# A change to a kernel

A Trainium2 kernel in Tile for eight cores. Each change is traced through the code before it is run; then its result is given, and at the end why.

## The inputs

From the reference program:

~~~python
D_MODEL = 2048
BATCH = 1
SEQ = 512
DEPTH = 1
GRID_W = 64
HEAD_DIM = 128
N_Q_HEADS = 8
N_KV_HEADS = 2
Q_PER_KV = N_Q_HEADS // N_KV_HEADS
ATTN_W = N_Q_HEADS * HEAD_DIM
KV_W = N_KV_HEADS * HEAD_DIM
ROPE_THETA = 10000.0
Q_BLOCK = 128
HYENA_W = D_MODEL - ATTN_W
HYENA_GROUPS = 8
HYENA_ORDER = 2
SHORT_TAPS = 3
FILTER_EMB = 33
FILTER_HIDDEN = 64
DECAY_TARGET = 1e-2
FAST_DECAY_PCT = 0.3
SLOW_DECAY_PCT = 1.5
IN_W = (HYENA_ORDER + 1) * HYENA_W + ATTN_W + 2 * KV_W + 2 * D_MODEL
D_FF = -(-8 * D_MODEL // (3 * 256)) * 256
EPS = 1e-6
kernel_name = "hybrid_hyena_gqa_gated_encoder"
_drawn_inputs = setup_float32
def setup_float32(seed: int = 0) -> dict:
    key = jax.random.key(0)
    ks = jax.random.split(key, 32)
    f32 = jnp.float32
    def dense(k, shape, fan_in):
        return jax.random.normal(k, (DEPTH,) + shape, f32) * (fan_in ** -0.5)
    def gain(k, n):
        return 1.0 + 0.05 * jax.random.normal(k, (DEPTH, n), f32)
    def small(k, shape):
        return 0.01 * jax.random.normal(k, (DEPTH,) + shape, f32)
    return {
        "x": jax.random.normal(ks[0], (BATCH, SEQ, D_MODEL), f32),
        "mix_norm_g": gain(ks[1], D_MODEL),
        "w_in": dense(ks[2], (D_MODEL, IN_W), D_MODEL),
        "b_gate": small(ks[3], (2 * D_MODEL,)),
        "hy_conv_w": dense(ks[4], (SHORT_TAPS, (HYENA_ORDER + 1) * HYENA_W), SHORT_TAPS),
        "hy_conv_b": small(ks[5], ((HYENA_ORDER + 1) * HYENA_W,)),
        "flt_w1": dense(ks[6], (FILTER_EMB, FILTER_HIDDEN), FILTER_EMB),
        "flt_b1": small(ks[7], (FILTER_HIDDEN,)),
        "flt_w2": dense(ks[8], (FILTER_HIDDEN, FILTER_HIDDEN), FILTER_HIDDEN),
        "flt_b2": small(ks[9], (FILTER_HIDDEN,)),
        "flt_w3": dense(ks[10], (FILTER_HIDDEN, FILTER_HIDDEN), FILTER_HIDDEN),
        "flt_b3": small(ks[11], (FILTER_HIDDEN,)),
        "flt_w4": dense(ks[12], (FILTER_HIDDEN, 2 * HYENA_W), FILTER_HIDDEN),
        "flt_freq": gain(ks[13], FILTER_HIDDEN),
        "hy_bias": jax.random.normal(ks[14], (DEPTH, HYENA_W), f32),
        "q_norm_g": gain(ks[15], HEAD_DIM),
        "k_norm_g": gain(ks[16], HEAD_DIM),
        "w_br_hyena": dense(ks[17], (HYENA_W, D_MODEL), HYENA_W),
        "w_br_attn": dense(ks[18], (ATTN_W, D_MODEL), ATTN_W),
        "w_out": dense(ks[19], (D_MODEL, D_MODEL), D_MODEL),
        "ffn_norm_g": gain(ks[20], D_MODEL),
        "w_ffn_gate": dense(ks[21], (D_MODEL, D_FF), D_MODEL),
        "w_ffn_up": dense(ks[22], (D_MODEL, D_FF), D_MODEL),
        "w_ffn_down": dense(ks[23], (D_FF, D_MODEL), D_FF),
    }
def setup_float32(seed=0):
    import zlib
    import numpy as np
    out = dict(_drawn_inputs(seed))
    spreads = {}
    factors = {'b_gate': 22.102,
     'hy_conv_b': 6.436,
     'flt_b1': 8.0,
     'flt_b2': 8.0,
     'flt_b3': 8.0,
     'flt_freq': 8.0,
     'q_norm_g': 8.0,
     'k_norm_g': 8.0}
    for name, (base, spread) in spreads.items():
        noise = np.random.default_rng([zlib.crc32(name.encode()), seed]).standard_normal(out[name].shape)
        drawn = base * np.exp(spread * noise) if base else spread * noise
        out[name] = __import__('jax').numpy.asarray(drawn.astype(out[name].dtype))
    for name, factor in factors.items():
        out[name] = (out[name] * factor).astype(out[name].dtype)
    return out
def setup_inputs():
    return {k: jnp.asarray(v).astype(jnp.bfloat16) for k, v in setup_float32(0).items()}
~~~

## The kernel

This version passes the check below.

~~~python
import contextlib
import math
import numpy as np
import ml_dtypes
import concourse.bass as bass
from concourse import mybir
BF = mybir.dt.bfloat16
FH = mybir.dt.float16
F32 = mybir.dt.float32
ACT = mybir.ActivationFunctionType
OP = mybir.AluOpType
AX = mybir.AxisListType
ALL8 = ("core_a", "core_b", "hbm")
EPS = 1e-6
def input_shard_spec():
    return {
        "x": (None, ALL8, None),
        "w_br_hyena": (None, None, ALL8),
        "w_br_attn": (None, None, ALL8),
        "w_out": (None, None, ALL8),
        "w_ffn_gate": (None, None, ALL8),
        "w_ffn_up": (None, None, ALL8),
        "w_ffn_down": (None, None, ALL8),
        "ffn_norm_g": (None, ALL8),
        "hy_bias": (None, ALL8),
    }
def _tables():
    n = 512
    f = np.arange(n) + 0.5
    t = np.arange(n)
    fl = f[:256]
    perm = np.concatenate([np.arange(0, n, 2), np.arange(1, n, 2)])
    w4 = 2 * np.pi * np.outer(perm + 0.5, fl) / 1024.0
    wk = 2 * np.pi * np.outer(perm, fl) / 1024.0
    def mat(a):
        q = a.shape[0] // 128
        return a.reshape(q, 128, -1).transpose(1, 0, 2).reshape(128, -1)
    dft = np.stack(
        [mat(np.cos(w4)), mat(np.sin(w4)), mat(np.cos(w4.T)), mat(np.sin(w4.T)), mat(np.cos(wk)), mat(np.sin(wk))], axis=1
    )
    dft = np.ascontiguousarray(dft).astype(ml_dtypes.bfloat16)
    pos = np.arange(n, dtype=np.float64)
    tt = pos / (n - 1)
    fb = np.linspace(1e-4, 15, 16)
    ang = (2.0 * math.pi * pos / n)[:, None] * fb[None, :]
    z = np.concatenate([tt[:, None], np.cos(ang), -np.sin(ang)], axis=-1)
    zT = np.ascontiguousarray(z.T).astype(np.float32)
    maxd = math.log(1e-2) / 0.3
    mind = math.log(1e-2) / 1.5
    deltas = np.abs(np.linspace(mind, maxd, 1024))
    dec = np.exp(-tt[:, None] * deltas[None, :])
    decb = dec.copy()
    decb[0] = 0.0
    d2 = np.stack([dec, decb], axis=1)
    d2 = d2[perm].reshape(4, 128, 2, 8, 128).transpose(3, 1, 0, 2, 4)
    d2 = np.ascontiguousarray(d2).astype(ml_dtypes.bfloat16)
    inv = 10000.0 ** (-np.arange(0, 64, 2) / 64.0)
    row = np.repeat(np.arange(8), 64)
    col = np.tile(np.arange(64), 8)
    ar = row[:, None] * inv[None]
    ac = col[:, None] * inv[None]
    C = np.concatenate([np.cos(ar), np.cos(ar), np.cos(ac), np.cos(ac)], -1)
    S = np.concatenate([-np.sin(ar), np.sin(ar), -np.sin(ac), np.sin(ac)], -1)
    rope = np.stack([C.reshape(4, 128, 128).transpose(1, 0, 2), S.reshape(4, 128, 128).transpose(1, 0, 2)], axis=1)
    tab = np.concatenate([np.eye(128), rope.reshape(128, -1)], axis=1)
    tab = np.ascontiguousarray(tab).astype(np.float16)
    return dft, zT, d2, tab
def kernel(tc, ins, outs):
    nc = tc.nc
    V, S, G, T = nc.vector, nc.scalar, nc.gpsimd, nc.tensor
    out = outs[0]
    pid = nc.partition_id()
    dft_np, zT_np, dec_np, tab_np = _tables()
    dft_d = nc.inline_tensor(dft_np, name="dft_tab")
    zT_d = nc.inline_tensor(zT_np, name="z_tab")
    dec_d = nc.inline_tensor(dec_np, name="dec_tab")
    tab_d = nc.inline_tensor(tab_np, name="half_tab")
    x = ins["x"][0]
    w_in = ins["w_in"][0]
    GR = [list(range(8))]
    es = contextlib.ExitStack()
    with es:
        P = es.enter_context(tc.sbuf_pool(name="persist", bufs=1))
        psM = es.enter_context(tc.psum_pool(name="psM", bufs=4))
        psA = es.enter_context(tc.psum_pool(name="psA", bufs=4))
        xgE = [P.tile([128, 8, 2, 256], BF, name=f"xgE{h}") for h in range(2)]
        ssE = [P.tile([128, 8, 2], F32, name=f"ssE{h}") for h in range(2)]
        tab = P.tile([128, 1152], FH, name="tab")
        idh = tab[:, 0:128]
        rope = tab[:, 128:1152].rearrange("p (m t d) -> p m t d", m=2, t=4)
        idf = P.tile([128, 128], F32, name="idf")
        idb = P.tile([128, 128], BF, name="idb")
        ones_b = P.tile([128, 1], BF, name="ones_b")
        ones_w = P.tile([128, 128], BF, name="ones_w")
        xoT = P.tile([128, 8, 2, 64], BF, name="xoT")
        colf = P.tile([128, 19], F32, name="colf")
        bg = P.tile([128, 4], F32, name="bg")
        cw = colf[:, 0:9].rearrange("p (j g) -> p g j", j=3)
        cb = colf[:, 9:12]
        hb = colf[:, 16:17]
        gf = colf[:, 17:19]
        cc = es.enter_context(contextlib.ExitStack())
        A = cc.enter_context(tc.sbuf_pool(name="phase1", bufs=1))
        hT = A.tile([128, 4, 8, 64, 4], FH, name="hT")
        stE = A.tile([128, 8, 1], F32, name="stE")
        wkv = A.tile([128, 16, 64], BF, name="wkv")
        sA = A.tile([128, 16, 256], BF, name="sA")
        sB = A.tile([128, 16, 256], BF, name="sB")
        wq = sB[:, :, 128:256]
        wh = [sB[:, :, 0:128], sA[:, :, 128:256], sA[:, :, 0:128]]
        wg = [A.tile([128, 16, 256], BF, name=f"wg{g}") for g in range(2)]
        dft = A.tile([128, 4, 1024], BF, name="dft")
        kvr = A.tile([128, 4, 64], FH, name="kvr")
        wbh = A.tile([128, 8, 256], BF, name="wbh")
        wba = A.tile([128, 8, 256], BF, name="wba")
        wo = A.tile([128, 16, 256], BF, name="wo")
        yhE = A.tile([128, 8, 512], BF, name="yhE")
        yaE = A.tile([128, 8, 512], BF, name="yaE")
        mE = [A.tile([128, 8, 2, 256], BF, name=f"mE{h}") for h in range(2)]
        thg = A.tile([128, 4, 512], BF, name="thg")
        yh = A.tile([128, 512], BF, name="yh")
        ya = A.tile([128, 512], BF, name="ya")
        qs = A.tile([128, 4, 128], FH, name="qs")
        qsq = A.tile([128, 4], F32, name="qsq")
        mo = [A.tile([128, 2, 256], BF, name=f"mo{h}") for h in range(2)]
        kvE = A.tile([128, 8, 4, 64], FH, name="kvE")
        h3E = A.tile([64, 8, 64], BF, name="h3E")
        colx = contextlib.ExitStack()
        col = colx.enter_context(
            tc.collective(
                replica_groups=GR,
                shared_outs=[xoT[:], hT[:], stE[:], h3E[:], kvE[:], yhE[:], yaE[:], mE[0][:], mE[1][:], xgE[0][:], xgE[1][:], ssE[0][:], ssE[1][:]],
                sems=20,
            )
        )
        def gather(c, dst, src, sem, pat="R p f -> S p R f", wait=True, kw="repeat"):
            inc = c.remote_dma_broadcast_einops(dst, src, remote_sem=sem, **{kw: pat})
            if wait:
                c.wait_inc(sem, inc, acquire=[dst])
            return inc
        Wp = tc.sbuf_pool(name="work", bufs=1, reuse_waits="tile")
        W = Wp.__enter__()
        xw = W.tile([128, 1024], BF, name="f0")
        sqj = A.tile([128, 1024], BF, name="Rb")
        hw = W.tile([128, 4, 64, 4], FH, name="f2")
        hx = W.tile([128, 8, 2, 64], BF, name="pr")
        def hk(i):
            return i // 4, i % 4, (i % 2) * 8 + (i // 4) * 2 + (i % 4) // 2
        def hmm(out_, w, i):
            a, kk, k = hk(i)
            T.matmul(out_, w[:, k], hT[:, a].rearrange("p r t k -> p k (r t)")[:, kk], start=i == 0, stop=i == 15)
        def hst(out_, w, i, tt):
            a, kk, k = hk(i)
            T.matmul(out_, hT[:, a].rearrange("p r t k -> p k (r t)")[:, kk, tt * 128 : tt * 128 + 128], w[:, k], start=i == 0 and tt == 0, stop=i == 15 and tt == 3)
        def wcols(lo, n):
            return w_in[:, bass.ds(lo, n)].rearrange("(k p) c -> p k c", p=128)
        ET = mybir.EngineType
        es.enter_context(
            tc.manual_schedule(engines={ET.SP, ET.Pool, ET.Activation, ET.DVE, ET.PE})
        )
        pw = P.tile([128, 4], F32, name="pw")
        gx = A.tile([16, 128], BF, name="gx")
        zT = A.tile([33, 64], F32, name="zT")
        w1b = A.tile([33, 64], BF, name="w1b")
        w23b = A.tile([64, 2, 64], BF, name="w23b")
        w4b = A.tile([64, 2, 128], BF, name="w4b")
        fv = A.tile([64, 4], BF, name="fv")
        gqk = A.tile([128, 2, 128], BF, name="gqk")
        gsw = A.tile([128, 2, 128], BF, name="gsw")
        rt = A.tile([128, 2, 2, 4, 128], FH, name="rt")
        rows = A.tile([19, 128], BF, name="rows")
        dec = A.tile([128, 4, 2, 128], BF, name="dec")
        flight = []
        def sp(dst, src, window=3):
            if len(flight) >= window:
                nc.sync.keepalive_nop([nc.sync.lower_ap(flight[-window])])
            nc.sync.dma_start(dst, src)
            flight.append(dst)
        def halves(dst, src, n, window=3):
            sp(dst[:, 0 : n // 2], src[:, 0 : n // 2], window)
            sp(dst[:, n // 2 : n], src[:, n // 2 : n], window)
        G.memset(idb[:], 0.0)
        G.affine_select(
            out=idb[:], in_=idb[:], compare_op=OP.not_equal, fill=1.0, base=0, pattern=[[-1, 128]], channel_multiplier=1
        )
        G.memset(pw[:], -0.5)
        S.dma_start(gx[:], ins["mix_norm_g"][0].rearrange("(k p) -> k p", p=128))
        nc.sync.dma_start(xw[:], x.rearrange("t (h f) -> (t h) f", h=2))
        sp(wq, wcols(3072 + pid * 128, 128))
        G.memset(ones_b[:], 1.0)
        G.memset(ones_w[:], 1.0)
        gxf = A.tile([128, 16], F32, name="gxf")
        w1 = A.tile([33, 64], F32, name="w1")
        w23 = A.tile([64, 2, 64], F32, name="w23")
        fvf = A.tile([64, 4], F32, name="fvf")
        fsc = A.tile([64, 1], F32, name="fsc")
        st = A.tile([128, 1], F32, name="st")
        r1 = A.tile([128, 4], F32, name="r1")
        jq = A.tile([128, 128], BF, name="jq")
        Rb = A.tile([128, 512], F32, name="Rb")
        MAG = 12582912.0
        mlp_h = [zT]
        def mlp(l):
            pf = psA.tile([64, 64], F32, name="pf", tag="aux")
            T.matmul(pf[:], w1[:] if l == 0 else w23[:, l - 1], mlp_h[0][:], start=True, stop=True)
            v = A.tile([64, 64], F32, name="fvt")
            n = A.tile([64, 64], F32, name="fnt")
            V.tensor_scalar(v[:], pf[:], fvf[:, l : l + 1], fsc[:], OP.add, OP.mult)
            V.tensor_scalar(n[:], v[:], MAG, -MAG, OP.add, OP.add)
            V.tensor_tensor(v[:], v[:], n[:], OP.subtract)
            h = A.tile([64, 64], BF if l == 2 else F32, name=f"fh{l}")
            S.activation(h[:], v[:], ACT.Sin, scale=6.283185)
            mlp_h[0] = h
        wz = A.tile([128, 512], BF, name="yh")
        V.memset(wz[:], 0.0)
        def warm(n):
            pz_ = psA.tile([128, 512], F32, name="pwarm", tag="aux")
            for _ in range(n):
                T.matmul(pz_[:], wz[:, 0:128], wz[:], start=True, stop=True)
        warm(4)
        S.activation(st[0:1], pw[0:1, 0:1], ACT.Square)
        S.activation(sqj[:], xw[:], ACT.Square, accum_out=st[:])
        V.tensor_copy(idf[:], idb[:])
        i2 = A.tile([128, 64], F32, name="i2")
        V.tensor_tensor(i2[:], idf[:, 0:128:2], idf[:, 1:128:2], OP.add)
        pgx = psA.tile([128, 16], BF, name="pgx", tag="aux")
        pts = []
        for a in range(2):
            pt = psA.tile([128, 4, 128], BF, name="pt", tag="aux")
            for q in range(4):
                T.transpose(pt[:, q], xw[:, (a * 4 + q) * 128 : (a * 4 + q + 1) * 128], idb[:])
            pts.append(pt)
            if a == 0:
                T.transpose(pgx[:], gx[:], idb[0:16, 0:16])
        V.tensor_copy(gxf[:], pgx[:])
        for a in range(2):
            gv = gxf[:].rearrange("p (h j) -> p j h", h=2)[:, 4 * a : 4 * a + 4]
            for b in range(2):
                V.tensor_tensor(
                    hw[:, 2 * a + b].rearrange("p t (j h) -> p j h t", h=2),
                    pts[a][:, 2 * b : 2 * b + 2].rearrange("p j (t h) -> p j h t", h=2),
                    gv[:, 2 * b : 2 * b + 2].unsqueeze(3).to_broadcast([128, 2, 2, 64]),
                    OP.mult,
                )
        for a in range(2):
            for h in range(2):
                S.copy(
                    hx[:, h * 4 + 2 * a : h * 4 + 2 * a + 2].rearrange("p s c t -> p (s c) t"),
                    pts[a][:].rearrange("p j (t h) -> p j h t", h=2)[:, :, h],
                )
        def gather_x(a):
            gather(col, hT[:, a], hw[:, a], col.sems[14 + a], "R p t k -> S p R t k")
        gather(col, stE[:], st[:], col.sems[18], "R p f -> S p R f")
        gather_x(0)
        gather_x(1)
        nc.sync.keepalive_nop([nc.sync.lower_ap(hw[:, 1])])
        sp(wkv[:], wcols(4096 + pid * 64, 64))
        nc.sync.keepalive_nop([nc.sync.lower_ap(wkv[:])])
        for a in range(2):
            for h in range(2):
                k0 = h * 8 + a * 4
                sp(wh[2][:, k0 : k0 + 4], wcols(2048 + pid * 128, 128)[:, k0 : k0 + 4], 4)
        halves(wh[1], wcols(1024 + pid * 128, 128), 16, 6)
        halves(wh[0], wcols(pid * 128, 128), 16)
        sp(tab[:], tab_d[:, :])
        halves(wg[0], wcols(4608 + pid * 256, 256), 16)
        sp(dec[:], dec_d[bass.ds(pid, 1)].rearrange("o p a b c -> (o p) a b c"))
        S.dma_start(zT[:], zT_d[:, bass.ds(pid * 64, 64)])
        S.dma_start(w1b[:], ins["flt_w1"][0])
        S.dma_start(w23b[:, 0], ins["flt_w2"][0])
        S.dma_start(w23b[:, 1], ins["flt_w3"][0])
        warm(4)
        pss_ = psA.tile([64, 8], F32, name="pss_", tag="aux")
        T.matmul(pss_[:], i2[:], stE[:].rearrange("p r o -> p (r o)"), start=True, stop=True)
        warm(3)
        rv = A.tile([64, 16], F32, name="rv")
        V.tensor_scalar(rv[:, 0:8], pss_[:], 1.0 / 2048, EPS, OP.mult, OP.add)
        G.tensor_tensor(rv[:, 8:16], rv[:, 0:8], pw[0:64, 0:1].to_broadcast([64, 8]), OP.pow)
        gather_x(2)
        gather_x(3)
        pr_ = bass.ds(pid * 128, 128)
        G.dma_start(rows[0:9], ins["hy_conv_w"][0].rearrange("j (g c) -> (j g) c", g=3)[:, pr_])
        G.dma_start(rows[9:12], ins["hy_conv_b"][0].rearrange("(g c) -> g c", g=3)[:, pr_])
        for q, nm in enumerate(["flt_b1", "flt_b2", "flt_b3", "flt_freq"]):
            G.dma_start(fv[:, q : q + 1], ins[nm][0].rearrange("(p o) -> p o", o=1))
        for g in range(2):
            G.dma_start(
                rows[12 + 2 * g : 14 + 2 * g],
                ins["b_gate"][0:1, bass.ds(g * 2048 + pid * 256, 256)].rearrange("o (c p) -> (o c) p", p=128),
            )
        G.dma_start(rows[16:17], ins["hy_bias"][:, :])
        G.dma_start(rows[17:19], ins["ffn_norm_g"].rearrange("o (c p) -> (o c) p", p=128))
        G.dma_start(gqk[:, 0], ins["q_norm_g"][0:1, :].to_broadcast([128, 128]))
        G.dma_start(gqk[:, 1], ins["k_norm_g"][0:1, :].to_broadcast([128, 128]))
        G.dma_start(w4b[:], ins["flt_w4"][0].rearrange("k (j c) -> k j c", j=2)[:, :, bass.ds(pid * 128, 128)])
        rh = A.tile([64, 2, 8], BF, name="rh")
        V.tensor_copy(rh[:, 0], rv[:, 8:16])
        V.tensor_tensor(rh[:, 1], rv[:, 8:16], rh[:, 0], OP.subtract)
        D = A.tile([128, 2, 512], BF, name="m01")
        for q in range(2):
            V.tensor_tensor(
                D[0:64, q].rearrange("p (r t) -> p r t", r=8),
                idb[0:64, 0:64].unsqueeze(1).to_broadcast([64, 8, 64]),
                rh[:, q].unsqueeze(2).to_broadcast([64, 8, 64]),
                OP.mult,
            )
        pq4 = psM.tile([128, 4, 128], F32, name="pq4", tag="mm")
        pkv4 = psM.tile([128, 4, 64], F32, name="pkv4", tag="mm")
        def qkv(dst, w, a):
            for tt in range(4):
                for i in range(4 * a, 4 * a + 4):
                    hst(dst[:, tt], w, i, tt)
        qkv(pq4, wq, 0)
        qkv(pq4, wq, 1)
        pr1 = psA.tile([128, 4], F32, name="pr1", tag="aux")
        for t4 in range(4):
            for q in range(2):
                T.matmul(pr1[:, t4 : t4 + 1], D[0:64, q, t4 * 128 : t4 * 128 + 128], ones_b[0:64], start=q == 0, stop=q == 1)
        V.tensor_copy(r1[:], pr1[:])
        pRb = psA.tile([128, 512], F32, name="pRb", tag="aux")
        for q in range(2):
            T.matmul(pRb[:], ones_w[0:64], D[0:64, q], start=q == 0, stop=q == 1)
        S.copy(Rb[:], pRb[:])
        qkv(pkv4, wkv, 0)
        qkv(pkv4, wkv, 1)
        qkv(pq4, wq, 2)
        qkv(pkv4, wkv, 2)
        qkv(pq4, wq, 3)
        qkv(pkv4, wkv, 3)
        V.tensor_tensor(kvr[:], pkv4[:], r1[:].unsqueeze(2).to_broadcast([128, 4, 64]), OP.mult)
        V.tensor_tensor(qs[:], pq4[:], r1[:].unsqueeze(2).to_broadcast([128, 4, 128]), OP.mult)
        for tt in range(4):
            S.activation(jq[:], qs[:, tt], ACT.Square, accum_out=qsq[:, tt : tt + 1])
        V.tensor_copy(w1[:], w1b[:])
        V.tensor_copy(fvf[:], fv[:])
        V.tensor_scalar(fsc[:], fvf[:, 3:4], 1.0 / (2.0 * math.pi), None, OP.mult)
        V.tensor_copy(w23[:], w23b[:])
        gather(col, kvE[:], kvr[:], col.sems[0], "R p t d -> S p R t d")
        dk = W.tile([128, 4, 1024], BF, name="dk")
        sp(dft[:, 0:2], dft_d[:, 0:2])
        sp(dk[:, 0:2], dft_d[:, 4:6])
        sp(dft[:, 2:4], dft_d[:, 2:4])
        halves(wg[1], wcols(4608 + 2048 + pid * 256, 256), 16)
        halves(wba, ins["w_br_attn"][0].rearrange("(k p) c -> p k c", p=128), 8)
        halves(wbh, ins["w_br_hyena"][0].rearrange("(k p) c -> p k c", p=128), 8)
        halves(wo, ins["w_out"][0].rearrange("(k p) c -> p k c", p=128), 16)
        rq = W.tile([128, 4], F32, name="rq")
        V.tensor_scalar(rq[:], qsq[:], 1.0 / 128, EPS, OP.mult, OP.add)
        G.tensor_tensor(rq[:], rq[:], pw[:, 0:4], OP.pow)
        V.tensor_scalar(rq[:], rq[:], 128.0**-0.5, None, OP.mult)
        uc = {}
        def hyena_mm(g, mid=None):
            ph = psM.tile([128, 512], F32, name="ph", tag="mm")
            for i in range(16):
                if i == 8 and mid is not None:
                    mid()
                hmm(ph[:], wh[g], i)
            return ph
        def hyena_conv(g, ph):
            up = W.tile([128, 514], FH, name=f"up{g % 2}")
            G.memset(up[:, 0:1], 0.0)
            G.memset(up[:, 513:514], 0.0)
            V.tensor_tensor(up[:, 1:513], ph[:], Rb[:], OP.mult)
            ac = W.tile([128, 512], F32, name="ac")
            S.activation(ac[:], up[:, 1:513], ACT.Identity, bias=cb[:, g : g + 1], scale=cw[:, g, 1:2])
            return up, ac
        def hyena_taps(g, up, ac, E=V):
            E.scalar_tensor_tensor(ac[:], up[:, 0:512], cw[:, g, 0:1], ac[:], OP.mult, OP.add)
            u = W.tile([128, 512], BF, name=f"u{g}")
            E.scalar_tensor_tensor(u[:], up[:, 2:514], cw[:, g, 2:3], ac[:], OP.mult, OP.add)
            uc[g] = u
        def rope_tables(a):
            gv = gqk[:, a].rearrange("p (a s d) -> p a s d", a=2, s=2)
            pv = gsw[:, a].rearrange("p (a s d) -> p a s d", a=2, s=2)
            for q in range(2):
                V.tensor_copy(pv[:, :, q], gv[:, :, 1 - q])
            V.tensor_tensor(rt[:, a, 0], rope[:, 0], gqk[:, a].unsqueeze(1).to_broadcast([128, 4, 128]), OP.mult)
            V.tensor_tensor(rt[:, a, 1], rope[:, 1], gsw[:, a].unsqueeze(1).to_broadcast([128, 4, 128]), OP.mult)
        def rope_apply(src, tab_, dst):
            t0 = W.tile([128, 4, 128], FH, name="rp0")
            t1 = W.tile([128, 4, 128], FH, name="rp1")
            V.tensor_tensor(t0[:], src[:], tab_[:, 0], OP.mult)
            sv = src[:].rearrange("p t (a s d) -> p (t a) s d", a=2, s=2)
            tv = tab_[:, 1].rearrange("p t (a s d) -> p (t a) s d", a=2, s=2)
            ov = t1[:].rearrange("p t (a s d) -> p (t a) s d", a=2, s=2)
            for q in range(2):
                V.tensor_tensor(ov[:, :, q], sv[:, :, 1 - q], tv[:, :, q], OP.mult)
            V.tensor_tensor(dst[:], t0[:], t1[:], OP.add)
        def head_transpose(src, dst, eng):
            pt = psA.tile([128, 4, 128], FH, name="ptq", tag="aux")
            for t4 in range(4):
                T.transpose(pt[:, t4], src[:, t4], idh)
            if eng is S:
                S.copy(dst[:], pt[:].rearrange("p a b -> p (a b)"))
            else:
                V.tensor_copy(dst[:], pt[:].rearrange("p a b -> p (a b)"))
        def gate_mm(g, c, mid=None):
            pg = psM.tile([128, 512], F32, name="pg", tag="mm")
            for i in range(16):
                if i == 8 and mid is not None:
                    mid()
                hmm(pg[:], wg[g][:, :, c * 128 : (c + 1) * 128], i)
            return pg
        def gate_evac(g, c, pg, defer=False):
            j = 2 * g + c
            tg = W.tile([128, 512], F32, name="f0")
            V.tensor_tensor(tg[:], pg[:], Rb[:], OP.mult)
            if defer:
                return tg, j
            gate_tanh(tg, j)
        def gate_tanh(tg, j):
            S.activation(thg[:, j], tg[:], ACT.Tanh, bias=bg[:, j : j + 1], scale=0.5)
        def tsel(q):
            lo = 256 * (q % 2) + q // 2
            return slice(lo, lo + 255, 2)
        def spectrum(pU, tabs, src):
            for p in range(2):
                for fc in range(2):
                    for j in range(2):
                        T.matmul(
                            pU[:, p, fc],
                            tabs[:, (2 * p + j) * 256 + fc * 128 : (2 * p + j) * 256 + fc * 128 + 128],
                            src[:, 2 * p + j],
                            start=j == 0,
                            stop=j == 1,
                        )
        def fold(E, dst, src):
            E.tensor_tensor(dst[:, :, 0], src[:, :, 0], src[:, :, 1], OP.add)
            E.tensor_tensor(dst[:, :, 1], src[:, :, 0], src[:, :, 1], OP.subtract)
        ph2 = hyena_mm(2, lambda: mlp(0))
        prow = psA.tile([128, 19], BF, name="prow", tag="aux")
        T.transpose(prow[:], rows[:], idb[0:19, 0:19])
        V.tensor_copy(colf[:], prow[:])
        V.tensor_scalar(bg[:], colf[:, 12:16], 0.5, None, OP.mult)
        mlp(1)
        up2 = hyena_conv(2, ph2)
        ph1 = hyena_mm(1, lambda: mlp(2))
        gather(col, h3E[:], mlp_h[0][:], col.sems[7])
        gather(col, xoT[:], hx[:], col.sems[19], "R p S c t -> S p R c t", kw="rearrange")
        hyena_taps(2, *up2)
        up1 = hyena_conv(1, ph1)
        rope_tables(0)
        hyena_taps(1, *up1)
        z = W.tile([128, 512], BF, name="z")
        V.tensor_tensor(z[:], uc[2][:], uc[1][:], OP.mult)
        rope_tables(1)
        bz = W.tile([128, 512], F32, name="bz")
        G.tensor_scalar(bz[:], z[:], hb, None, OP.mult)
        qr = W.tile([128, 4, 128], FH, name="qr")
        rope_apply(qs, rt[:, 0], qr)
        ph0 = hyena_mm(0)
        g2 = V.snap((pid // 4) * 2)
        ko = W.tile([128, 4, 128], FH, name="ko")
        vo = W.tile([128, 4, 128], FH, name="vo")
        V.tensor_copy(ko[:].rearrange("p t (r d) -> p r t d", r=2), kvE[:, bass.ds(g2, 2)])
        V.tensor_copy(vo[:].rearrange("p t (r d) -> p r t d", r=2), kvE[:, bass.ds(g2 + 4, 2)])
        ksq = W.tile([128, 4], F32, name="ksq")
        for t4 in range(4):
            S.activation(jq[:], ko[:, t4], ACT.Square, accum_out=ksq[:, t4 : t4 + 1])
        V.tensor_scalar(ksq[:], ksq[:], 1.0 / 128, EPS, OP.mult, OP.add)
        G.tensor_tensor(ksq[:], ksq[:], pw[:, 0:4], OP.pow)
        zt = W.tile([128, 4, 128], BF, name="zt")
        pz = psA.tile([128, 4, 128], BF, name="pz", tag="aux")
        for t4 in range(4):
            T.transpose(pz[:, t4], z[:, tsel(t4)], idb[:])
        S.copy(zt[:], pz[:])
        up0 = hyena_conv(0, ph0)
        pg0 = gate_mm(0, 0)
        qT = W.tile([128, 512], FH, name="qT")
        kT = W.tile([128, 512], FH, name="kT")
        head_transpose(qr, qT, S)
        h3 = h3E[:].rearrange("p r t -> p (r t)")
        kr = W.tile([128, 4, 2, 128], BF, name="f0")
        ka = W.tile([128, 8, 2, 128], BF, name="pT")[:, 0:4]
        for t4 in range(4):
            pk = psA.tile([128, 256], F32, name="pk", tag="aux")
            T.matmul(pk[:], h3[:, tsel(t4)], w4b[:].rearrange("p a b -> p (a b)"), start=True, stop=True)
            V.tensor_tensor(kr[:, t4].rearrange("p a b -> p (a b)"), pk[:], dec[:, t4].rearrange("p a b -> p (a b)"), OP.mult)
        S.activation(ka, kr[:], ACT.Abs)
        ed = W.tile([128, 2, 4, 128], BF, name="f2")
        V.tensor_tensor(ed[:, 0], kr[:, :, 0], kr[:, :, 1], OP.add)
        V.tensor_tensor(ed[:, 1], kr[:, :, 1], kr[:, :, 0], OP.subtract)
        for t4 in range(4):
            V.tensor_scalar(ko[:, t4], ko[:, t4], ksq[:, t4 : t4 + 1], None, OP.mult)
        kro = W.tile([128, 4, 128], FH, name="kro")
        rope_apply(ko, rt[:, 1], kro)
        gate_evac(0, 0, pg0)
        hyena_taps(0, *up0)
        pg1 = gate_mm(0, 1)
        head_transpose(kro, kT, S)
        U = W.tile([128, 2, 2, 256], BF, name="U")
        Ue = dk[:, 2].rearrange("p (m e f) -> p m e f", m=2, e=2)
        for m in range(2):
            pU = psA.tile([128, 2, 2, 128], F32, name="pU", tag="aux")
            spectrum(pU, dft[:, m], zt)
            S.copy(Ue[:, m], pU[:].rearrange("p a b c -> p a (b c)"))
        fold(G, U, Ue)
        mx = W.tile([128, 4], F32, name="mx")
        sm = W.tile([128, 4], F32, name="sm")
        ri = W.tile([128, 4], F32, name="ri")
        pr = W.tile([128, 4, 512], FH, name="pr")
        dgr = W.tile([128, 4, 128], FH, name="ko")
        invn = W.tile([128, 1], F32, name="invn")
        Kf = W.tile([128, 2, 2, 256], BF, name="Kf")
        Ke = dk[:, 3].rearrange("p (m e f) -> p m e f", m=2, e=2)
        pS, pK = [], []
        pn = psM.tile([128, 1], F32, name="pn", tag="mm")
        def score(t4):
            pS.append(psA.tile([128, 512], F32, name="pS", tag="aux"))
            T.matmul(pS[t4][:], qT[:, t4 * 128 : (t4 + 1) * 128], kT[:], start=True, stop=True)
        for m in range(2):
            score(2 * m)
            score(2 * m + 1)
            if m == 0:
                for t4 in range(4):
                    for a in range(2):
                        T.matmul(pn[:], ka[:, t4, a], ones_b[:], start=(t4 == 0 and a == 0), stop=(t4 == 3 and a == 1))
            pK.append(psM.tile([128, 2, 2, 128], F32, name="pK", tag="mm"))
            spectrum(pK[m], dk[:, m], ed[:, m])
        pg2 = gate_mm(1, 0)
        def soft_exp(t4):
            c1 = slice(t4, t4 + 1)
            V.tensor_tensor(mx[:, c1], mx[:, c1], rq[:, c1], OP.mult)
            S.activation(pr[:, t4], pS[t4][:], ACT.Exp, bias=mx[:, c1], scale=rq[:, c1], accum_out=sm[:, c1])
            if t4 in (1, 2):
                S.copy(Ke[:, t4 - 1], pK[t4 - 1][:].rearrange("p a b c -> p a (b c)"))
        for t4 in range(4):
            V.tensor_reduce(mx[:, t4 : t4 + 1], pS[t4][:], AX.X, OP.max, negate=True)
            if t4 > 0:
                soft_exp(t4 - 1)
            if t4 == 1:
                tg1 = gate_evac(0, 1, pg1, defer=True)
        V.tensor_scalar(invn[:], pn[:], 512.0, None, OP.mult)
        soft_exp(3)
        gate_tanh(*tg1)
        V.reciprocal(invn[:], invn[:])
        V.reciprocal(ri[:, 0:1], sm[:, 0:1])
        for t4 in range(4):
            if t4 < 3:
                V.reciprocal(ri[:, t4 + 1 : t4 + 2], sm[:, t4 + 1 : t4 + 2])
            V.tensor_scalar(dgr[:, t4], idh, ri[:, t4 : t4 + 1], None, OP.mult)
        fold(V, Kf, Ke)
        Y = W.tile([128, 8, 2, 256], BF, name="dk")
        pT = W.tile([128, 4, 512], FH, name="pT")
        for kc in range(4):
            pp = psA.tile([128, 512], F32, name="pp", tag="aux")
            for t4 in range(4):
                T.matmul(
                    pp[:, t4 * 128 : (t4 + 1) * 128],
                    pr[:, t4, kc * 128 : (kc + 1) * 128],
                    dgr[:, t4],
                    start=True,
                    stop=True,
                )
            if kc % 2:
                V.tensor_copy(pT[:, kc], pp[:])
            else:
                S.copy(pT[:, kc], pp[:])
        V.tensor_tensor(Y[:, 2], U[:, 0], Kf[:, 0], OP.mult)
        V.tensor_tensor(Y[:, 3], U[:, 1], Kf[:, 1], OP.mult)
        V.tensor_tensor(Y[:, 0], Y[:, 2], Y[:, 3], OP.add)
        V.tensor_tensor(Y[:, 4], U[:, 1], Kf[:, 0], OP.mult)
        V.tensor_tensor(Y[:, 5], U[:, 0], Kf[:, 1], OP.mult)
        V.tensor_tensor(Y[:, 1], Y[:, 4], Y[:, 5], OP.subtract)
        Yf = Y[:, 6:8]
        V.tensor_tensor(Yf[:, 0], Y[:, 0:2, 0], Y[:, 0:2, 1], OP.add)
        V.tensor_tensor(Yf[:, 1], Y[:, 0:2, 0], Y[:, 0:2, 1], OP.subtract)
        pY = psA.tile([128, 512], F32, name="pY", tag="aux")
        for kc in range(4):
            T.matmul(pY[:], vo[:, kc], pT[:, kc], start=kc == 0, stop=kc == 3)
        S.copy(ya[:], pY[:])
        gather(col, yaE[:], ya[:], col.sems[1])
        pC = psA.tile([128, 2, 256], F32, name="pC", tag="aux")
        def inverse():
            for p in range(2):
                for m in range(2):
                    for fc in range(2):
                        T.matmul(
                            pC[:, p],
                            Yf[:, p, m, fc * 128 : fc * 128 + 128],
                            dft[:, 2 + m, fc * 512 + p * 256 : fc * 512 + p * 256 + 256],
                            start=m == 0 and fc == 0,
                            stop=m == 1 and fc == 1,
                        )
        pg3 = gate_mm(1, 1, inverse)
        bzv = bz[:].rearrange("p (t e) -> p e t", e=2)
        V.scalar_tensor_tensor(bzv, pC[:], invn[:], bzv, OP.mult, OP.add)
        V.tensor_tensor(yh[:], bz[:], uc[0][:], OP.mult)
        gather(col, yhE[:], yh[:], col.sems[2])
        gate_evac(1, 0, pg2)
        gate_evac(1, 1, pg3)
        Wp.__exit__(None, None, None)
        wgv = ins["w_ffn_gate"][0].rearrange("(k p) c -> p k c", p=128)
        wuv = ins["w_ffn_up"][0].rearrange("(k p) c -> p k c", p=128)
        gw = [A.tile([128, 16, 256], BF, name="sA"), A.tile([128, 16, 256], BF, name="wg0")]
        uw = [A.tile([128, 16, 256], BF, name="sB"), A.tile([128, 16, 256], BF, name="wg1")]
        halves(gw[0], wgv[:, :, 0:256], 16)
        halves(uw[0], wuv[:, :, 0:256], 16)
        def late(dst, src, q, after):
            nc.sync.keepalive_nop([nc.sync.lower_ap(after)])
            sp(dst[:, 8 * q : 8 * q + 8], src[:, 8 * q : 8 * q + 8, 256:512])
        late(gw[1], wgv, 0, ya[:])
        late(gw[1], wgv, 1, yhE[:])
        mid = tc.sbuf_pool(name="mid", bufs=1, reuse_waits="tile")
        mid_ = mid.__enter__()
        m0 = mid_.tile([128, 4, 256], F32, name="m0")
        m1 = mid_.tile([128, 4, 256], F32, name="m1")
        hc = [(hf, c) for hf in range(2) for c in range(2)]
        for q, (hf, c) in enumerate(hc):
            ts_ = slice(hf * 256, hf * 256 + 256)
            pa = psM.tile([128, 256], F32, name="pa", tag="mm")
            for k in range(8):
                T.matmul(pa[:], wba[:, k, c * 128 : (c + 1) * 128], yaE[:, k, ts_], start=k == 0, stop=k == 7)
            V.scalar_tensor_tensor(m0[:, q], thg[:, 2 + c, ts_], 1.0, pa[:], OP.add, OP.mult)
        for q, (hf, c) in enumerate(hc):
            ts_ = slice(hf * 256, hf * 256 + 256)
            pb = psM.tile([128, 256], F32, name="pb", tag="mm")
            for k in range(8):
                T.matmul(pb[:], wbh[:, k, c * 128 : (c + 1) * 128], yhE[:, k, ts_], start=k == 0, stop=k == 7)
            V.scalar_tensor_tensor(m1[:, q], thg[:, c, ts_], 1.0, pb[:], OP.add, OP.mult)
            V.tensor_tensor(mo[hf][:, c], m0[:, q], m1[:, q], OP.add)
            gather(col, mE[hf][:, :, c], mo[hf][:, c], col.sems[3 + 2 * hf + c])
        mid.__exit__(None, None, None)
        x1h = P.tile([128, 2, 512], BF, name="x1h")
        sqs = []
        ssos = []
        def stats(hf):
            pss = psA.tile([128, 2], F32, name="pss", tag="aux")
            for b in range(2):
                for c in range(2):
                    T.matmul(
                        pss[:, b : b + 1], sqs[hf][c][:, b * 128 : b * 128 + 128], ones_b[:], start=c == 0, stop=c == 1
                    )
            sso = P.tile([128, 2], F32, name=f"sso{hf}")
            V.tensor_copy(sso[:], pss[:])
            ssos.append(sso)
            gather(col, ssE[hf][:], sso[:], col.sems[12 + hf], "R p f -> S p R f")
        R2 = [A.tile([128, 256], F32, name=n) for n in ("qs", "ya")]
        xgb = A.tile([128, 2, 2, 256], BF, name="wkv")
        x1b = A.tile([128, 2, 256], F32, name="Rb")
        for hf in range(2):
            ts_ = slice(hf * 256, hf * 256 + 256)
            xg = xgb[:, hf]
            sqs.append([])
            for c in range(2):
                po = psM.tile([128, 256], F32, name="po", tag="mm")
                for k in range(16):
                    T.matmul(
                        po[:], wo[:, 2 * (k % 8) + k // 8, c * 128 : (c + 1) * 128], mE[hf][:, k % 8, k // 8], start=k == 0, stop=k == 15
                    )
                if hf == 1 and c == 0:
                    stats(0)
                x1 = x1b[:, c]
                V.scalar_tensor_tensor(
                    x1.rearrange("p (r t) -> p r t", r=4),
                    po[:].rearrange("p (r t) -> p r t", r=4),
                    0.5,
                    xoT[:, 4 * hf : 4 * hf + 4, c],
                    OP.mult,
                    OP.add,
                )
                V.tensor_scalar(xg[:, c], x1, gf[:, c : c + 1], None, OP.mult)
                gather(col, xgE[hf][:, :, c], xg[:, c], col.sems[8 + 2 * hf + c])
                sq = P.tile([128, 256], BF, name=f"sq{c}")
                S.activation(sq[:], x1, ACT.Square)
                sqs[hf].append(sq)
                V.tensor_copy(x1h[:, c, ts_], x1)
        def proj(w, lo, hf):
            p = psM.tile([128, 256], F32, name="pf2", tag="mm")
            for k in range(16):
                T.matmul(
                    p[:], w[:, 2 * (k % 8) + k // 8, lo : lo + 128], xgE[hf][:, k % 8, k // 8], start=k == 0, stop=k == 15
                )
            return p
        dgs = []
        def norm_scale(hf):
            rs = P.tile([128, 4], F32, name=f"rs{hf}")
            V.tensor_reduce(rs[:, 0:2], ssE[hf][:].rearrange("p r t -> p t r"), AX.X, OP.add)
            V.tensor_scalar(rs[:, 0:2], rs[:, 0:2], 1.0 / 2048, EPS, OP.mult, OP.add)
            G.tensor_tensor(rs[:, 2:4], rs[:, 0:2], pw[:, 0:2], OP.pow)
            rb = P.tile([128, 2], BF, name=f"rb{hf}")
            V.tensor_copy(rb[:], rs[:, 2:4])
            V.tensor_tensor(rs[:, 0:2], rs[:, 2:4], rb[:], OP.subtract)
            V.tensor_copy(rs[:, 2:4], rb[:])
            dg = A.tile([128, 2, 2, 128], BF, name="m01")
            for b in range(2):
                V.tensor_scalar(dg[:, b, 0], idb[:], rs[:, 2 + b : 3 + b], None, OP.mult)
                V.tensor_scalar(dg[:, b, 1], idb[:], rs[:, b : b + 1], None, OP.mult)
            dgs.append(dg)
        late(uw[1], wuv, 0, xgE[0][:, :, 1])
        late(uw[1], wuv, 1, xgE[1][:, :, 1])
        first = proj(gw[0], 0, 0)
        norm_scale(0)
        stats(1)
        spg = P.tile([1, 2], F32, name="spg")
        sp(spg[:], ssos[1][0:1, :])
        colx.close()
        B = es.enter_context(tc.sbuf_pool(name="phase2", bufs=1, reuse_waits="tile"))
        wd = B.tile([128, 44, 256], BF, name="wd")
        gt = A.tile([128, 16, 512], BF, name="hT")
        gw.append(gt[:, :, 0:256])
        uw.append(gt[:, :, 256:384])
        hid = [
            [A.tile([128, 8, 2, 256], BF, name=n) for n in ("yhE", "yaE")],
            [A.tile([128, 8, 2, 256], BF, name=n) for n in ("mE0", "mE1")],
        ]
        hid[0].append(A.tile([128, 8, 1, 256], BF, name="wbh"))
        hid[1].append(A.tile([128, 8, 1, 256], BF, name="wba"))
        hmx = [B.tile([128, 9, 256], BF, name=f"hmx{h}") for h in range(2)]
        oE = [A.tile([128, 2, 8, 256], BF, name=n) for n in ("dft", "wo")]
        for lo, w, dst in ((512, wgv, gt[:, :, 0:192]), (512, wuv, gt[:, :, 256:384]), (640, wuv, gt[:, :, 192:256])):
            n = dst.shape[2]
            for q in range(2):
                sp(dst[:, 8 * q : 8 * q + 8], w[:, 8 * q : 8 * q + 8, lo : lo + n])
        wdv = ins["w_ffn_down"][0].rearrange("(r q) c -> r q c", r=8)
        for r in range(8):
            sp(wd[:, r * 5 : r * 5 + 5], wdv[r, 0:640].rearrange("(c p) n -> p c n", p=128))
        for q in range(2):
            sp(
                wd[q * 64 : q * 64 + 64, 40:44],
                ins["w_ffn_down"][0].rearrange("(j s q) c -> s q j c", j=4, s=2)[q, 640:704],
            )
        c2 = es.enter_context(
            tc.collective(
                replica_groups=GR,
                shared_outs=[t[:] for t in hid[0] + hid[1] + hmx + oE],
                sems=12,
            )
        )
        def norm_bcast(hf):
            pR = psA.tile([128, 2, 128], F32, name="pR", tag="aux")
            for b in range(2):
                for q in range(2):
                    T.matmul(pR[:, b], ones_w[:], dgs[hf][:, b, q], start=q == 0, stop=q == 1)
            V.tensor_copy(R2[hf][:], pR[:].rearrange("p b t -> p (b t)"))
        ho = [A.tile([128, 8, 256], BF, name=n) for n in ("kvE", "thg")]
        def pair(c, hf, p=None):
            if p is None:
                p = proj(gw[c // 2], (c % 2) * 128, hf)
            else:
                p2 = proj(uw[0], 0, hf)
                norm_bcast(0)
            t = B.tile([128, 256], F32, name=f"ft{c % 2}")
            V.tensor_tensor(t[:], p[:], R2[hf][:], OP.mult)
            s = B.tile([128, 256], F32, name=f"fs{c % 2}")
            S.activation(s[:], t[:], ACT.Silu)
            p = p2 if (c, hf) == (0, 0) else proj(uw[c // 2], (c % 2) * 128, hf)
            u = B.tile([128, 256], F32, name=f"fu{c % 2}")
            V.tensor_tensor(u[:], p[:], R2[hf][:], OP.mult)
            V.tensor_tensor(ho[hf][:, c], u[:], s[:], OP.mult)
        def mixed(hf):
            p = proj(gw[2], 128, hf)
            mx4 = A.tile([128, 4, 256], F32, name="rt")
            t = mx4[0:64, 0]
            V.tensor_tensor(t, p[0:64], R2[hf][0:64], OP.mult)
            s = mx4[:, 1]
            S.activation(s[0:64], t, ACT.Silu)
            S.activation(s[64:128], t, ACT.Silu)
            u = mx4[:, 2]
            V.tensor_tensor(u[64:128], p[64:128], R2[hf][64:128], OP.mult)
            V.tensor_tensor(u[0:64], p[64:128], R2[hf][64:128], OP.mult)
            V.tensor_tensor(ho[hf][:, 5], u, s, OP.mult)
        for j in range(3):
            for hf in range(2):
                if j == 0 and hf == 1:
                    norm_bcast(1)
                sem = c2.sems[3 * hf + j]
                pair(2 * j, hf, first if (j, hf) == (0, 0) else None)
                if j == 0 and hf == 0:
                    norm_scale(1)
                if j < 2:
                    pair(2 * j + 1, hf)
                    gather(c2, hid[hf][j][:], ho[hf][:, 2 * j : 2 * j + 2], sem, "R p c f -> S p R c f")
                else:
                    mixed(hf)
                    i1 = gather(c2, hid[hf][2][:], ho[hf][:, 4:5], sem, "R p c f -> S p R c f", wait=False)
                    i2 = gather(c2, hmx[hf][0:64, 1:9], ho[hf][0:64, 5], sem, "R p f -> S p R f", wait=False)
                    i3 = gather(c2, hmx[hf][64:128, 0:8], ho[hf][64:128, 5], sem, "R p f -> S p R f", wait=False)
                    c2.wait_inc(sem, i1 + i2 + i3, acquire=[hid[hf][2][:], hmx[hf][:]])
        def down(hf, b, lo, n, oo):
            tl = slice(b * 128, b * 128 + 128)
            tg = slice(hf * 256 + b * 128, hf * 256 + b * 128 + 128)
            p = psM.tile([128, n], F32, name="pd", tag="mm")
            cs = slice(lo, lo + n)
            first = True
            for c in range(5):
                for r in range(8):
                    T.matmul(p[:], hid[hf][c // 2][:, r, c % 2, tl], wd[:, r * 5 + c, cs], start=first, stop=False)
                    first = False
            for j in range(4):
                T.matmul(p[:], hmx[hf][:, 2 * j + 1, tl], wd[:, 40 + j, cs], start=False, stop=False)
            for c in range(n // 128):
                T.matmul(
                    p[:, c * 128 : c * 128 + 128],
                    x1h[:, lo // 128 + c, tg],
                    idb[:],
                    start=False,
                    stop=c == n // 128 - 1,
                )
            V.tensor_copy(oo[:, cs], p[:])
        for hf in range(2):
            for b in range(2):
                oo = B.tile([128, 256], BF, name=f"oo{b}")
                ns = 2 if hf == 1 and b == 1 else 1
                w = 256 // ns
                dst = oE[hf][:, b]
                t0 = hf * 256 + b * 128
                orow = out[0, t0 : t0 + 128, :].rearrange("p (r c) -> p r c", r=8)
                parts = [(0, 0, 128)] if ns == 1 else [(0, 0, 128), (1, 0, 64), (1, 64, 128)]
                for i, (q, p0, p1) in enumerate(parts):
                    if p0 == 0:
                        down(hf, b, q * w, w, oo)
                    gather(
                        c2,
                        dst[p0:p1, :, q * w : q * w + w],
                        oo[p0:p1, q * w : q * w + w],
                        c2.sems[6 + hf * 2 + b + i],
                        "R p c -> S p R c",
                    )
                    if ns == 1:
                        nc.sync.dma_start(orow, dst)
                    elif q == 1:
                        eng = nc.sync if p0 == 0 else nc.scalar
                        eng.dma_start(orow[p0:p1], dst[p0:p1])
~~~

## The check

Each version is built for the chip and then run in the instruction-level simulator with its race detector on. The run must end, and the outputs must be finite and agree with the reference within bounds. A version can fail by a data race, a semaphore race, a deadlock, NaN or inf, wrong values, a read of memory that it has not written, or a refusal by the build. The simulator fills memory that was never written with NaN and refuses most reads of bytes that still belong to an earlier tile. Tile gives a tile its slot at its first write; tiles of one tag take their slots in the order in which the code first writes them, while other ready work may be reordered; a deadlock over slots is found when the kernel is built.

## Change 1, to the kernel above

~~~diff
--- before.py
+++ after.py
@@ -801,24 +801,41 @@
         for hf in range(2):
             for b in range(2):
                 oo = B.tile([128, 256], BF, name=f"oo{b}")
-                ns = 2 if hf == 1 and b == 1 else 1
-                w = 256 // ns
                 dst = oE[hf][:, b]
                 t0 = hf * 256 + b * 128
-                orow = out[0, t0 : t0 + 128, :].rearrange("p (r c) -> p r c", r=8)
-                parts = [(0, 0, 128)] if ns == 1 else [(0, 0, 128), (1, 0, 64), (1, 64, 128)]
-                for i, (q, p0, p1) in enumerate(parts):
-                    if p0 == 0:
-                        down(hf, b, q * w, w, oo)
-                    gather(
-                        c2,
-                        dst[p0:p1, :, q * w : q * w + w],
-                        oo[p0:p1, q * w : q * w + w],
-                        c2.sems[6 + hf * 2 + b + i],
-                        "R p c -> S p R c",
-                    )
-                    if ns == 1:
-                        nc.sync.dma_start(orow, dst)
-                    elif q == 1:
-                        eng = nc.sync if p0 == 0 else nc.scalar
-                        eng.dma_start(orow[p0:p1], dst[p0:p1])
+                if hf == 0 or b == 0:
+                    down(hf, b, 0, 256, oo)
+                    gather(c2, dst, oo[:], c2.sems[6 + hf * 2 + b], "R p c -> S p R c")
+                    nc.sync.dma_start(out[0, t0 : t0 + 128, :].rearrange("p (r c) -> p r c", r=8), dst)
+        oT = B.tile([128, 2, 2, 64], BF, name="oT")
+        of = B.tile([64, 2, 256], BF, name="of")
+        fin = [oE[1][0:64, 1], oE[0][0:64, 0]]
+        def down_t(th, c, mid=None):
+            p = psM.tile([128, 64], F32, name="pdt", tag="mm")
+            tl = slice(128 + th * 64, 192 + th * 64)
+            cs = slice(c * 128, c * 128 + 128)
+            for n in range(44):
+                if n == 12 and mid is not None:
+                    mid()
+                if n < 40:
+                    q, r = n // 8, n % 8
+                    T.matmul(p[:], wd[:, r * 5 + q, cs], hid[1][q // 2][:, r, q % 2, tl], start=n == 0, stop=False)
+                else:
+                    T.matmul(p[:], wd[:, n, cs], hmx[1][:, 2 * (n - 40) + 1, tl], start=False, stop=n == 43)
+            V.tensor_tensor(oT[:, th, c], p[:], x1h[:, c, 384 + th * 64 : 448 + th * 64], OP.add)
+        def turn(th, c):
+            pt = psA.tile([64, 128], BF, name="pto", tag="aux")
+            T.transpose(pt[:], oT[:, th, c], idb[:])
+            V.tensor_copy(of[:, th, c * 128 : c * 128 + 128], pt[:])
+        def send(th):
+            gather(c2, fin[th], of[:, th], c2.sems[9 + th], "R p c -> S p R c")
+            t0 = 384 + th * 64
+            nc.sync.dma_start(out[0, t0 : t0 + 64, :].rearrange("p (r c) -> p r c", r=8), fin[th])
+        def turn_send(th):
+            turn(th, 1)
+            send(th)
+        down_t(0, 0)
+        down_t(0, 1, lambda: turn(0, 0))
+        down_t(1, 0, lambda: turn_send(0))
+        down_t(1, 1, lambda: turn(1, 0))
+        turn_send(1)
~~~

### Trace

1. The diff, in order.
 - The output loop loses `ns`, `w`, `parts`. Tiles (0,0), (0,1), (1,0) keep `down(hf, b, 0, 256, oo)`, a gather on `c2.sems[6]`, `[7]`, `[8]` and a sync DMA. For (1,1) only `oo` is requested.
 - New B tiles: `oT` [128,2,2,64] BF and `of` [64,2,256] BF.
 - `fin = [oE[1][0:64, 1], oE[0][0:64, 0]]`: destinations of the last two gathers.
 - `down_t`: psM tag "mm", [128,64] F32, operands swapped, residual added on VectorE into `oT`.
 - `turn`: psA tag "aux", [64,128] BF transpose, copied into `of`.
 - `send`: gather on `c2.sems[9 + th]`, then a sync DMA to 64 output rows.
 - The five calls at the end interleave these through `mid`.

2. Loop and semaphores. The index 6+hf*2+b gives 6, 7, 8 for the three remaining trips; `send` uses 9 and 10. The loop over j took 0 to 5, and `sems=12` allows up to 11. No semaphore is used twice, so no increment of one gather can meet the wait of another. The second `oo1` is requested for (1,1) and never written; a slot comes only at the first write, so it takes none and waits for none.

3. Does `down_t` compute the right block? Output is lhsT.T @ rhs. At th=0, c=0, n=0: `wd[:, 0, 0:128]` is [128,128], `hid[1][0][:, 0, 0, 128:192]` is [128,64], the result is [128 columns, 64 tokens]. At n=17, q=2 and r=1: `wd[:, 11]` against `hid[1][1][:, 1, 0]`, the pair r*5+c that `down` uses. At n=39: q=4, r=7, `hid[1][2][:, 7, 0]`; that tile has size 1 in this dim and 4 % 2 = 0. At n=43: `wd[:, 43]` with `hmx[1][:, 7]`, matching 2*j+1 at j=3. `start` holds at n=0 and `stop` at n=43. Products and contraction rows agree with `down`.

4. Residual. `down` added `x1h` through the identity with tokens hf*256+b*128 = 384 on. Now VectorE adds `x1h[:, c, 384 + th*64 : 448 + th*64]`, [128,64], with one PSUM input and one SBUF input, both from partition 0. `x1h` is feature by token, as `p` is. The output is bf16 in SBUF, which VectorE may write. Values hold.

5. Transposes. `T.transpose(pt[:], oT[:, th, c], idb[:])` takes [128,64] and gives [64,128] in BF, the input's dtype. The write is unit step and even length, the form the Trainium skill's PSUM page gives as landing each element at its own address. VectorE reads it and fills `of[:, th, c*128 : c*128+128]`. `turn(0,0)` runs inside `down_t(0,1)`, `turn(0,1)` inside `down_t(1,0)`, `turn(1,0)` inside `down_t(1,1)`, and `turn(1,1)` last, so both halves of `of[:, th]` are written before each `send`.

6. Does a transpose in the middle of an accumulation clear another group's bits? At n=12 of `down_t(0,1)` the group sits in an "mm" slot and `pto` in an "aux" slot; two live tiles do not share a bank. The clearing is per bank, so the partial sum survives. Slots: four "mm" tiles are requested after the loop's three, each released after the VectorE add that does not depend on later work; "aux" holds one `pto` at a time with four slots. At n=12 TensorE waits only for adds already issued. No cycle.

7. Space. `oT` takes 512 bytes and `of` 1024 per partition, beside `wd` at 22528; the growth is small.

8. Gather shapes. `of[:, th]` is [64,256], `fin[th]` is [64,8,256], pattern "R p c -> S p R c", as for `dst` and `oo`. The output DMA writes rows 384 to 447, then 448 to 511. Together with the loop's 384 rows all 512 are covered.

9. First destination. `fin[0]` is `oE[1][0:64, 1]`. The loop's (1,1) no longer writes it, and no other gather in c2 names it. It is written once by the peers and read once after the wait. Clean.

10. Second destination. `fin[1]` is `oE[0][0:64, 0]`, which is part of `dst` at hf=0, b=0. So on each core these bytes are written by gather (0,0) on sems[6], read by `nc.sync.dma_start(out[0, 0:128, :]..., dst)`, then written again by gather th=1 on sems[10]. In the earlier code every region of `oE` was written once. The question: what holds core S's second write until core R's output DMA has finished reading?

11. On one core, Tile tracks the read of `dst` and places the local `wait_inc(..., acquire=[dst])` and the core's own send after it. The write into R's memory, however, is issued by S. S's send waits for `of[:, 1]`, which comes from `hid[1]`, `hmx[1]`, `wd` and `x1h`. It also follows S's own earlier waits on sems 6 to 9. Those semaphores show that R sent its parts, and R's sends read only R's `oo` or `of`. None of them needs R's output DMA to have completed, and that DMA signals nothing to S.

12. Could queue order on R close it? The DMA page of the Trainium skill states that two DMAs on the same queue are not ordered at completion and that completion semaphores are the ordering available. R's later sync DMAs reach no peer anyway. The collective is opened once with `oE` in `shared_outs`; any ready handshake at that point precedes the first write. A handshake made anew for a second write to the same bytes is not visible in the printed lines; the earlier lines open c2 afresh before reusing `yhE` and `mE0` under other uses.

13. Timing: between the read and the second write lie two full `down` blocks and four `down_t` groups. The data would probably be correct by value, yet the read on R and the write from S stay unordered on every schedule.

14. Weighing. Arithmetic, shapes, PSUM banks, slots, space and semaphore indices hold. The one fault is the reuse of `oE[0][0:64, 0]` as a remote destination while a peer's output DMA may still read it. A race detector that follows all eight cores should name it. The remaining doubt is a hidden ready signal per broadcast, which would order it. The forecast is a data race.

Verdict before the run: it fails with a data race (chance of passing: 33 in 100).

### Result

The version failed with a data race.

~~~text
concourse.bass_interp.WorkerRaceCondition: Worker process crashed during simulation: 1 (exit code 1), 2 (exit code 1), 3 (exit code -15), 5 (exit code 1), 6 (exit code 1), 7 (exit code 1), 8 (exit code 1)
Worker 1 raised bass_rust.RaceCondition: Multi-core race on dft_1188: prior op issued by core 6, current op issued by core 6 (detected on core 0)
WRITE(dft_1188) without proper synchronization with prior op WRITE(dft_1188) that updates collective_6_88 to 24, but this WRITE only waited on collective_6_88 >= 16.
Prior Instruction I-1757 :  PL RemoteDMABroadcastHostgenTriggerAnt wait:S[DVE_88]>=193 out=[dt.bfloat16@dft_1188_set:[[4096, 128], [1, 2048]]] in=[dt.bfloat16@oo0_1708_set:[[256, 128], [1, 256]]] contiguous_bytes=512 remote_sem=107 remote_sem_name=collective_6_88 local_sem_update=SyncUpdate(sync_type='semaphore', id=121, ant_name='DMAHOSTGEN0_88', update_mode='sem-add-imm', update_value=16, update_reg=None) src_stride_d=0 src_stride_i=262144 src_stride_j=0 dst_stride_s=512 dst_stride_i=262144 dst_stride_j=0 dim_i=128 dim_j=1 dst_shared=False cce=0 cce_dtype=0 replica_group_size=8 port_peer_onl [cut]
Current Instruction I-2066 :  PL RemoteDMABroadcastHostgenTriggerAnt wait:S[DVE_88]>=203 out=[dt.bfloat16@dft_1188_set:[[4096, 64], [1, 2048]]] in=[dt.bfloat16@of_1866_set+256:[[512, 64], [1, 256]]] contiguous_bytes=512 remote_sem=111 remote_sem_name=collective_10_88 local_sem_update=SyncUpdate(sync_type='semaphore', id=121, ant_name='DMAHOSTGEN0_88', update_mode='sem-add-imm', update_value=16, update_reg=None) src_stride_d=0 src_stride_i=262144 src_stride_j=0 dst_stride_s=512 dst_stride_i=262144 dst_stride_j=0 dim_i=64 dim_j=1 dst_shared=False cce=0 cce_dtype=0 replica_group_size=8 port_peer_ [cut]
Prior Instruction Traceback:
File "kernel.py", line 808, in kernel
gather(c2, dst, oo[:], c2.sems[6 + hf * 2 + b], "R p c -> S p R c")
File "kernel.py", line 137, in gather
[cut]
~~~

## Why change 1 failed

Another version passed the same check. Against the failing version:

~~~diff
--- before.py
+++ after.py
@@ -708,6 +708,7 @@
         hid[1].append(A.tile([128, 8, 1, 256], BF, name="wba"))
         hmx = [B.tile([128, 9, 256], BF, name=f"hmx{h}") for h in range(2)]
         oE = [A.tile([128, 2, 8, 256], BF, name=n) for n in ("dft", "wo")]
+        oL = B.tile([128, 8, 256], BF, name="oL")
         for lo, w, dst in ((512, wgv, gt[:, :, 0:192]), (512, wuv, gt[:, :, 256:384]), (640, wuv, gt[:, :, 192:256])):
             n = dst.shape[2]
             for q in range(2):
@@ -723,7 +724,7 @@
         c2 = es.enter_context(
             tc.collective(
                 replica_groups=GR,
-                shared_outs=[t[:] for t in hid[0] + hid[1] + hmx + oE],
+                shared_outs=[t[:] for t in hid[0] + hid[1] + hmx + oE + [oL]],
                 sems=12,
             )
         )
@@ -809,7 +810,7 @@
                     nc.sync.dma_start(out[0, t0 : t0 + 128, :].rearrange("p (r c) -> p r c", r=8), dst)
         oT = B.tile([128, 2, 2, 64], BF, name="oT")
         of = B.tile([64, 2, 256], BF, name="of")
-        fin = [oE[1][0:64, 1], oE[0][0:64, 0]]
+        fin = [oE[1][0:64, 1], oL[0:64]]
         def down_t(th, c, mid=None):
             p = psM.tile([128, 64], F32, name="pdt", tag="mm")
             tl = slice(128 + th * 64, 192 + th * 64)
~~~

The rule, from the code, the message and the way the collective counts: bytes that a gather has pushed into a peer's buffer may be pushed again by another gather only when the sender knows the first push has landed. `fin = [oE[1][0:64, 1], oE[0][0:64, 0]]` makes the th=1 gather push into bytes that the (0,0) gather already pushed on `c2.sems[6]`. Here both pushes come from core 6 into core 0's `dft` tile.

The first brings collective_6 to 24. Likely 16 remained from `col.sems[6]`, the `mE[1]` gather, and four senders add 2 each. The second push prints only `wait:S[DVE_88]>=203`, and the detector finds `>= 16` known, the earlier collective's count. Nothing core 6 waited on shows its own first push landed in core 0.

The passing kernel used the same gather lines, but each region of `oE` was a destination once.

The repair gives `fin[1]` its own tile: `oL = B.tile(...)`, `+ [oL]` in `shared_outs`, and `oL[0:64]` in `fin`. Each byte is then pushed once in c2, which cures the race. It also removes the overwrite of core 0's output read that the trace named.

On a chip two `down` blocks and four `down_t` groups separate the pushes, so no harm is shown and only the checker objects, though the Trainium skill's DMA page gives no order between DMAs except a completion semaphore.

The trace in hindsight. The forecast was right. Step 10 decided it: it names both gathers into `oE[0][0:64, 0]`. The message names two pushes by core 6, where steps 10 to 14 weighed a peer's output read against the push; the printed part of the message does not name that read.

Step 2 is too wide in "No semaphore is used twice": `c2.sems[2]` and `c2.sems[5]` each take three gathers, under one wait for their sum. Step 3 is false: "`wd[:, 11]`" at n=17; with q=2, r=1, r*5+q is 7. Step 11 is too wide in "It also follows S's own earlier waits on sems 6 to 9": `wait_inc` by itself holds no engine, and of those four waits only the one on sems 6 acquires bytes that this send's destination touches.

Step 14 left open a hidden ready signal per broadcast; the result settles that none ordered this pair. The recounted space, row ranges and loop semaphore indices hold.

To carry over. When a change points a push gather at a slice another gather of the same collective already filled, check what tells each sender that its first push landed at the peer; a local `wait_inc` on the first gather's own semaphore does not.
